# A change to a kernel

A Trainium2 kernel in raw Bass. Each change is traced through the code before it is run; then its result is given, and at the end why.

## The inputs

From the reference program:

~~~python
D_MODEL = 1024
BATCH = 1
SEQ = 512
DEPTH = 2
N_MIXERS = 2
EPS = 1e-6
ATTN_HEADS = 16
ATTN_KV_HEADS = 4
ATTN_HEAD_DIM = D_MODEL // ATTN_HEADS
ATTN_GROUP = ATTN_HEADS // ATTN_KV_HEADS
WINDOW = 128
BLOCK = 128
ROPE_THETA = 500000.0
ROPE_DIM = ATTN_HEAD_DIM // 4
Q_W = ATTN_HEADS * ATTN_HEAD_DIM
KV_W = ATTN_KV_HEADS * ATTN_HEAD_DIM
MEM_LEN = 256
MEM_HEADS = 4
MEM_HEAD_DIM = 128
MEM_W = MEM_HEADS * MEM_HEAD_DIM
LRU_WIDTH = D_MODEL
LRU_BLOCKS = 8
LRU_BLOCK_DIM = LRU_WIDTH // LRU_BLOCKS
LRU_C = 8.0
CONV_WIDTH = 4
CONV_LEFT = (CONV_WIDTH - 1) // 2
ATTN_IN_W = Q_W + 2 * KV_W + MEM_W
LRU_IN_W = 2 * LRU_WIDTH + MEM_W
MIX_OUT_W = Q_W + MEM_W
D_FF = 4 * D_MODEL
NEG = -1e30
GRID_W = 64
WIN_H_MAX = 8
WIN_W = 16
COL_BLOCK = 16
COL_SLAB = 32
NA_HEADS = 8
NA_HEAD_DIM = 64
NA_WIDTH = NA_HEADS * NA_HEAD_DIM
GLA_HEADS = 4
GLA_DK = 64
GLA_DV = 128
GLA_QK_WIDTH = GLA_HEADS * GLA_DK
GLA_V_WIDTH = GLA_HEADS * GLA_DV
GLA_GATE_RANK = 16
GLA_TAU = 16.0
def setup_inputs(seed=0):
    out = dict(first_inputs(seed))
    for name, value in second_inputs(seed + 1).items():
        if name != "x":
            out[name + "_2"] = value
    return out
def setup_inputs(seed=0):
    import zlib
    import numpy as np
    out = dict(_drawn_inputs(seed))
    spreads = {}
    factors = {'mem_norm': 7.019,
     'attn_sinks': 8.0,
     'lru_ba': 36.867,
     'lru_bx': 8.0,
     'ffn1_norm_2': 4.528,
     'na_rpb_2': 3.245,
     'na_gain_2': 16.299,
     'gla_gain_2': 27.004,
     'ffn2_norm_2': 6.389,
     'b_gate_f_2': 2.939,
     'b_gate_b_2': 2.746}
    for name, (base, spread) in spreads.items():
        noise = np.random.default_rng([zlib.crc32(name.encode()), seed]).standard_normal(out[name].shape)
        drawn = base * np.exp(spread * noise) if base else spread * noise
        out[name] = __import__('jax').numpy.asarray(drawn.astype(out[name].dtype))
    for name, factor in factors.items():
        out[name] = (out[name] * factor).astype(out[name].dtype)
    return out
~~~

## The kernel

This version passes the check below. Parts that the changes do not touch are left out, as marked.

~~~python
import itertools
import math
import numpy as np
import concourse.bass as bass
from concourse import mybir
F32 = mybir.dt.float32
F32R = mybir.dt.float32r
I32 = mybir.dt.int32
U8 = mybir.dt.uint8
ALU = mybir.AluOpType
ACT = mybir.ActivationFunctionType
AX_X = mybir.AxisListType.X
P = 128
D = 1024
DT = D // P
S = 512
SB = S // P
# ... lines 18 to 30 left out
GLA_HEADS, GLA_DK, GLA_DV = 4, 64, 128
# ... lines 32 to 37 left out
for _name, _w in (("mem_norm", DT), ("norm", 12 * DT), ("conv_w", DT * CONV), ("conv_b", DT), ("ba", 2 * DT),
                  ("bx", 2 * DT), ("lam", 2 * DT), ("b_gate", DEPTH * 4), ("gla_gain", DEPTH), ("na_gain", DEPTH * 4),
# ... lines 40 to 56 left out
        self.last = last
def plan():
    ph = []
    norm = 0
    for l in range(DEPTH):
        if l == 0:
            ph.append(Phase("in1_0", "proj", 8, 16, 2, norm=norm, layer=0))
# ... lines 64 to 77 left out
    for l in range(DEPTH):
        for f in range(2):
# ... lines 80 to 84 left out
            if f == 0:
                ph.append(Phase(f"in2_{l}", "proj", 12, 16, 2, norm=norm, layer=2 + l))
# ... lines 87 to 89 left out
    at = dict(slab=0, hid=0, swi=0)
    for p in ph:
        p.at = dict(at)
# ... lines 93 to 112 left out
MEM_SPLITS = {1: 2, 4: 3, 9: 4, 10: 5, 12: 6, 13: 7, 16: 8, 17: 9}
OUT_FILL = {17: (0, 0, 4), 18: (0, 4, 8), 19: (1, 0, 4)}
STEPS = [256, 128] + LEVELS
NSTEP = len(STEPS)
# ... lines 117 to 123 stand in the diff
    if H == 128:
        return [((2 * d + m) * P, (2 * m + d) * P, (2 * m + 1 - d) * P, P) for d in range(2) for m in range(2)]
    return [(m * 256, (m + 2 * d) * P, (2 - 2 * d) * P, 256) for m in range(2)]
def program(nc, a, out):
    def sem(name):
        return nc.alloc_semaphore(name)
    base = 16512
    KB = 1024
    def at(name, shape, dt, off):
        return nc.alloc_sbuf_tensor_at(name, [P] + shape, dt, offset=base + off)
    o_x, o_xg, o_raw, o_spl, o_mem, o_big, o_const = (0, 16 * KB, 48 * KB, 64 * KB, 96 * KB, 112 * KB, 192 * KB)
# ... lines 135 to 151 left out
    proj = at("proj", [24, S], F32, o_big)
# ... lines 153 to 160 left out
    mixG_hi = at("mixG_hi", [4, S], F32R, o_big + 64 * KB)
    mixG_lo = at("mixG_lo", [4, S], F32R, o_big + 72 * KB)
# ... lines 163 to 168 left out
    vtok_w = at("vtok_w", [SB, WIN_KV * WIN_D], F32, o_big + 20 * KB)
# ... lines 170 to 187 left out
    gsum = at("gsum", [2, 2, S], F32, o_big + 16 * KB)
    att = at("att", [GLA_HEADS, SB * SB, P], F32, o_xg)
    fac = at("fac", [2, 2, 2, S], F32, o_big)
    dec = at("dec", [2, 2, 2, S], F32, o_big + 64 * KB)
# ... lines 192 to 198 stand in the diff
    l_e = at("l_e", [2, 2, S], F32, o_big + 70 * KB)
    c = [o_const]
    def const(name, shape, dt=F32):
        size = int(np.prod(shape)) * mybir.dt.size(dt)
        t = at(name, shape, dt, c[0])
        c[0] += (size + 31) // 32 * 32
        return t
    ident = const("ident", [P])
    ones = const("ones", [P])
    vec = const("vec", [NVEC])
    r_bc = const("r_bc", [S])
    l_y = at("l_y", [2, S], F32, c[0])
    ssq = const("ssq", [S])
    sq = const("sq", [S])
    l_w = at("l_w", [2, S], F32, c[0])
    tmp = const("tmp", [2, S])
    win_mask = const("win_mask", [3 * P])
    na_mask = const("na_mask", [3, SLAB_C])
    wgate = const("wgate", [256])
    mx = const("mx", [4])
    nmx = const("nmx", [2, 4])
    smx = const("smx", [2, 4])
    esink = const("esink", [2, 4])
    rowsum = const("rowsum", [2, 4])
    den = const("den", [4])
    rec = const("rec", [4])
    nss = const("nss", [1])
    nvar = const("nvar", [1])
    npow = const("npow", [1])
    neg_half = const("neg_half", [1])
    eps_c = const("eps_c", [1])
    eps2_c = const("eps2_c", [1])
# ... lines 231 to 236 stand in the diff
    mem_rms = sq[:, 0:MEM]
    mid_sq, mid_ss = tmp[:, 0, :], tmp[:, 1, :]
    ps = nc.alloc_psum_tensor("ps", [P, 8, BANK], F32)
# ... lines 240 to 249 left out
    evac = sem("evac")
# ... lines 251 to 323 left out
    a_read = sem("a_read")
    go_psum = sem("go_psum")
    gsq_done = sem("gsq_done")
# ... lines 327 to 332 stand in the diff
    lam_e = sem("lam_e")
    wg_in = [sem(f"wg_in{n}") for n in range(5)]
    cv0 = sem("cv0")
# ... lines 336 to 369 left out
    g_step = sem("g_step")
    gy_ready = sem("gy_ready")
# ... lines 372 to 378 left out
    def window_units():
        us = []
        for pair, half, b in itertools.product(range(2), range(2), range(SB)):
            u = Unit()
            kbs = [k for k in (b - 1, b, b + 1) if 0 <= k < SB]
# ... lines 384 to 386 left out
            u.q = [proj[g * WIN_D:(g + 1) * WIN_D, pair * 4 + i, b * P:(b + 1) * P] for g, i in heads]
            u.k = [proj[g * WIN_D:(g + 1) * WIN_D, 8 + pair, k0:k0 + u.nk * P] for g, i in heads]
            u.mask = win_mask[:, (kbs[0] - b + 1) * P:(kbs[0] - b + 1 + u.nk) * P]\
                .unsqueeze(1).to_broadcast([P, 2, u.nk * P])
            u.scale = WIN_D ** -0.5
# ... lines 392 to 400 left out
    def memory_units(l):
# ... lines 402 to 404 left out
        for b, h0 in itertools.product(range(SB), range(0, MEM_HEADS, nh)):
            u = Unit()
            u.nk, u.d, u.kind, u.layer, u.nh = MEM // P, MEM_D, "memory", l, nh
            u.q = [proj[:, q0 + h0 + i, b * P:(b + 1) * P] for i in range(nh)]
            u.k = [mk[l][:, h0 + i, :] for i in range(nh)]
            u.mask, u.scale = None, MEM_D ** -0.5
# ... lines 411 to 418 left out
    def near_units(l):
        us = []
        for j in range(NCB):
            c0 = j * CB + NA_OFF[j]
            for half in range(2):
# ... lines 424 to 426 left out
                for h in (half * 4 + i for i in NEAR_ORDER):
                    lo = NA_D * (h % 2)
                    u.q.append(proj[lo:lo + NA_D, h // 2, j * P:(j + 1) * P])
                    u.k.append(proj[lo:lo + NA_D, 4 + h // 2, :].rearrange("p (r c) -> p r c", c=COLS)
                               [:, :, c0:c0 + SLAB_C])
                u.mask = bias_n[:, j % 2, half * 4:half * 4 + 4, :]
                u.scale = NA_D ** -0.5
# ... lines 434 to 497 left out
    def _(sp):
# ... lines 499 to 506 left out
        sp.dma_start(ident[:], a["ident"]).then_inc(const_in, 16)
        sp.dma_start(na_mask[:], a["na_mask"]).then_inc(const_in, 16)
        for p in PHASES:
            w = p.tiles * P
            if p.name == "in1_1":
                sp.wait_ge(o_psum, SECTIONS["window"][-1].n + 1)
                sp.dma_start(wg_lru[:], a["gates"][:, 0:4].rearrange("p n w -> p n w")).then_inc(wg_in[0], 16)
                for j in range(p.slabs):
# ... lines 515 to 517 left out
                    if 5 <= j < 9:
                        sp.wait_ge(g_mm, j - 4)
                        sp.dma_start(wg_lru[:, j - 5, :], a["gates"][:, j - 1]).then_inc(wg_in[j - 4], 16)
# ... lines 521 to 531 left out
    def _(pool):
# ... lines 533 to 544 left out
        def squares(n, wait, own=DT):
# ... lines 546 to 625 left out
        def exponents(l):
            pool.wait_ge(gs_done, l + 1)
            pool.wait_ge(o_psum, SECTIONS[f"near{l}"][-1].n + 1)
            for s, H in enumerate(STEPS):
# ... lines 630 to 632 left out
                for part in range(2):
                    for f in range(2):
                        to = dec[:, s % 2, part, f, :].rearrange("p (n u h) -> p n u h", u=2, h=H)
                        for u in range(2):
                            d = 1 - (part + u) % 2
                            sums = gsum[:, d, f, :]
# ... lines 639 to 644 left out
        for p in PHASES:
            if p.name == "out1_1":
                n = gained(MIX_NEXT)
                squares(n, lambda m: pool.wait_ge(evac, 3 * m + half_out(0, 0)), 4)
                for b in range(4):
                    pool.wait_ge(half_sq, b + 1)
                    pool.wait_ge(ssq_ready, 4 + b + DT * n)
                    pool.tensor_tensor(ssq[:], ssq[:], tmp[:, b % 2, :], ALU.add).then_inc(ssq_ready, 1)
# ... lines 653 to 666 left out
    def _(pe):
        def token_rms(n):
# ... lines 669 to 671 left out
            if n == 0:
                pe.matmul(ps[:, 7, :], ones[:], x_sq[:, 0, :], start=True, stop=True).then_inc(ss_mm, 1)
            elif n == gained(MID + 1):
                pe.wait_ge(mid_ss_ready, DT)
                pe.matmul(ps[:, 6, :], ones[:], mid_ss, start=True, stop=True).then_inc(mid_mm, 1)
                pe.matmul(ps[:, 7, :], ones[:], ssq[:], start=True, stop=False)
                pe.matmul(ps[:, 7, :], eps_ones[:], mid_ss, start=False, stop=True).then_inc(ss_mm, 1)
            else:
                pe.matmul(ps[:, 7, :], ones[:], ssq[:], start=True, stop=True).then_inc(ss_mm, 1)
        def memory_sums():
            pe.wait_ge(mem_sq_done, 1)
            pe.matmul(ps[:, 6, 0:MEM], ones[:], mem_sq[:, 0, :], start=True, stop=True).then_inc(mem_ss, 1)
# ... lines 684 to 697 left out
        def product(p, src, ready=None, base_ready=0, rms=None, late=None):
            s0 = p.at["slab"]
            def slab(i, q, between=None):
# ... lines 701 to 706 left out
                for b, k in order:
                    if ready is not None:
                        pe.wait_ge(ready, base_ready + k + 1)
                    if late is not None and k >= 4:
                        pe.wait_ge(gy_ready, late + k - 3)
# ... lines 712 to 800 left out
        def weigh(u):
            pe.wait_ge(pt_ready, u.n + 1)
            if u.n:
                pe.wait_ge(o_ready, u.n)
            for i in range(u.nh):
                for kb in range(u.nk):
                    last = pe.matmul(ps[:, u.o_bank, u.o_col + i * u.d:u.o_col + (i + 1) * u.d],
                                     turned(u)[:, kb, i * P:(i + 1) * P], u.v[kb][i], start=(kb == 0), stop=(kb == u.nk - 1))
            last.then_inc(o_psum, 1)
# ... lines 810 to 901 left out
        def mixer():
# ... lines 903 to 918 left out
            def gates(n):
                pe.wait_ge(wg_in[max(0, n - 3)], 16)
                pe.wait_ge(conv_done, n + 1)
                if n == 0:
                    pe.wait_ge(ss_rt, gained(MIX_NORM) + 1)
                else:
                    pe.wait_ge(gate_read, n)
                for g in range(4):
                    last = pe.matmul(ps[:, 4 + g, :], wg_lru[:, n % 4, g * P:(g + 1) * P], xc[:, n % 3, :],
                                     start=True, stop=True)
                last.then_inc(g_mm, 1)
# ... lines 930 to 947 left out
            for n in range(DT):
                gates(n)
# ... lines 950 to 956 left out
            for n, u in enumerate(M1):
# ... lines 958 to 964 left out
                weigh(u)
# ... lines 966 to 980 left out
        def gla_prep(l):
# ... lines 982 to 989 left out
            for b in range(SB):
                for h in range(4):
                    last = pe.transpose(ps[:, b, h * P:(h + 1) * P], proj[:, 16 + h, b * P:(b + 1) * P], ident[:])
            last.then_inc(vt_psum, 1)
        def gla(l):
            pe.wait_ge(gprep, l + 1)
            for hd in range(GLA_HEADS):
                f, lo = hd // 2, GLA_DK * (hd % 2)
                for b in range(SB):
                    last = pe.matmul(ps[:, hd, b * P:(b + 1) * P], proj[lo:lo + GLA_DK, 14 + f, b * P:(b + 1) * P],
                                     proj[lo:lo + GLA_DK, 12 + f, b * P:(b + 1) * P], start=True, stop=True)
            last.then_inc(a_psum, 1)
            for j, (s, d) in enumerate(PRODUCTS):
# ... lines 1003 to 1007 left out
                for hd in range(GLA_HEADS):
                    lo = GLA_DK * (hd % 2)
                    queries, keys = (fac[lo:lo + GLA_DK, s % 2, part, hd // 2, :] for part in range(2))
                    for c0, s0, t0, w in level_products(STEPS[s], d):
                        last = pe.matmul(ps[:, 4 * (j % 2) + hd, c0:c0 + w], keys[:, s0:s0 + P],
# ... lines 1013 to 1033 stand in the diff
            if p.kind == "memory":
                continue
            elif p.name == "in1_0":
                first_projection(p)
                attention(SECTIONS["window"])
            elif p.kind == "proj":
# ... lines 1040 to 1055 left out
            elif p.kind == "resid" and p.src == "mix":
                if p.layer == 0:
                    src = lambda k: (mixA_hi[:, k, :], mixA_lo[:, k, :])
                else:
                    src = lambda k: ((mixN_hi[:, k, :], mixN_lo[:, k, :]) if k < 4 else
                                     (mixG_hi[:, k - 4, :], mixG_lo[:, k - 4, :]))
                product(p, src, late=GLA_HEADS * (p.layer - 2) if p.layer >= 2 else None)
# ... lines 1063 to 1069 left out
    def _(act):
        def split_high(s, q, w, i=0, stride=0):
# ... lines 1072 to 1074 left out
            act.activation(w_hi[:, q, 0:w], w_raw[:, q, 0:w], ACT.Copy).then_inc(hi_done, 1)
# ... lines 1076 to 1098 left out
        def epilogue(p):
            s0 = p.at["slab"]
            def relu2(i, q):
                for b in range(2):
                    j = 4 * i + (2 * q + b)
                    act.wait_ge(hval, j + (p.at["hid"] + 1))
                    act.activation(pick(hid_hi, j), tmp[:, b, :], ACT.Copy).then_inc(hid_h, 1)
            def swiglu(i, q):
                j = 2 * i + q
                act.wait_ge(evac, 2 * Q * i + (EV0 + Q * (s0 + q) + 2))
                act.activation(tmp[:, 0, :], tmp[:, 0, :], ACT.Silu).then_inc(silu_done, 1)
                act.wait_ge(hval, j + (p.at["hid"] + 1))
                act.activation(pick(hid_hi, j), tmp[:, 1, :], ACT.Copy).then_inc(hid_h, 1)
            def resid(i, q):
                if not p.last or p.next_norm == NORMS - 1:
                    return
                for b in range(p.blocks):
# ... lines 1116 to 1119 left out
                    act.activation(pick(xg_hi, m), pick(x, m), ACT.Copy, scale=g).then_inc(xg_h, 1)
# ... lines 1121 to 1123 left out
            return {"relu2": relu2, "swiglu": swiglu, "resid": resid,
                    "proj": proj_done if p.name == "in1_0" else lambda i, q: None}[p.kind]
        def rms(n):
            act.wait_ge(ss_mm, gained(n) + 1)
            act.activation(r_bc[:], ps[:, 7, :], ACT.Sqrt, bias=(eps2_c if n == MID + 1 else eps_c)[:],
                           scale=1.0 / D).then_inc(ss_rt, 1)
            if n == MID + 1:
                act.wait_ge(mid_mm, 1)
                act.activation(sq[:], ps[:, 6, :], ACT.Sqrt, bias=eps_c[:], scale=1.0 / D).then_inc(mid_rt, 1)
        def memory_high():
            for k in range(DT):
                act.wait_ge(mem_g, k + 1)
                act.activation(mem_hi[:, k, :], mem_raw[:, k, :], ACT.Copy).then_inc(mem_h, 1)
        def first_tables(slab):
            if slab == 0:
                act.wait_ge(lam_s1, 1)
                act.activation(lam_s[:, 1, :], lam_s[:, 0, :], ACT.Exp, scale=-1.0).then_inc(lam_e, 1)
            if slab == 2:
                act.wait_ge(mem_ss, 1)
                act.activation(mem_rms, ps[:, 6, 0:MEM], ACT.Sqrt, bias=eps_c[:], scale=1.0 / D).then_inc(mem_rt, 1)
# ... lines 1144 to 1151 left out
        def exponentials(u, n):
# ... lines 1153 to 1156 left out
            for i in range(u.nh):
                last = act.activation(s_[:, i, :], s_[:, i, :], ACT.Exp, bias=nmx[:, u.n % 2, i:i + 1],
# ... lines 1159 to 1163 left out
        def take_turned(u, n):
# ... lines 1165 to 1167 left out
            act.activation(turned(u), turned_ps(u), ACT.Copy).then_inc(pt_ready, 1)
        def attention(us):
            if us is not SECTIONS["window"]:
                exponentials(us[0], 0)
            for n, u in enumerate(us):
# ... lines 1173 to 1178 left out
                if u.kind == "near" and u.last:
# ... lines 1180 to 1182 left out
                    act.activation(sq[:], tmp[:, u.f % 2, :], ACT.Square, accum_out=nss[:]).then_inc(nss_done, 1)
        def values(dsts, n0):
            for n, dst in enumerate(dsts):
                act.wait_ge(vt_psum, n0 + n + 1)
                act.activation(dst, ps[:, 4 + n % 2, :], ACT.Copy).then_inc(vt_ready, 1)
        def mixer():
# ... lines 1189 to 1191 left out
            def first_tap(n):
                act.wait_ge(evac, mixed_in(n))
                if n >= 3:
                    act.wait_ge(v_done, n - 2)
                    act.wait_ge(g_mm, n - 2)
                act.activation(xc[:, n % 3, :], proj[:, n, :], ACT.Identity, bias=v("conv_b", n),
                               scale=v("conv_w", 4 * n + 1)).then_inc(cv0, 1)
            def gelu_square(n):
                act.wait_ge(evac, mixed_in(8 + n))
                if n >= 2:
# ... lines 1202 to 1208 stand in the diff
                act.wait_ge(g_mm, n + 1)
                for g in range(4):
                    dst = (l_t, l_v)[g % 2][:, h, g // 2, :]
                    last = act.activation(dst, ps[:, 4 + g, :], ACT.Tanh, bias=hb[:, 4 * n + g:4 * n + g + 1], scale=0.5)
                last.then_inc(gate_read, 1)
                act.wait_ge(gate_read, n + 1)
                for d in range(2):
                    c = DT * d + n
                    act.activation(l_e[:, h, d, :], l_t[:, h, d, :], ACT.Exp, bias=lam[:, 5, c:c + 1],
                                   scale=lam[:, 5, c:c + 1]).then_inc(te_e, 1)
                act.wait_ge(te_e, 2 * (n + 1))
                for d in range(2):
                    c = DT * d + n
# ... lines 1222 to 1227 stand in the diff
            def gelu_tanh(n):
                y = l_y[:, n % 2, :]
                act.wait_ge(gelu_in, n + 1)
                act.activation(y, y, ACT.Tanh, scale=math.sqrt(2 / math.pi)).then_inc(gelu_done, 1)
            def root(n):
                act.wait_ge(sqrt_in, n + 1)
                act.activation(l_t[:, n % 2], l_t[:, n % 2], ACT.Sqrt).then_inc(sqrt_done, 1)
            def high(n):
                act.wait_ge(y_done, n + 1)
                act.activation(mixL_hi[:, n, :], l_y[:, n % 2, :], ACT.Copy).then_inc(y_hi, 1)
            def next_high(h, b):
                m = 4 * h + b
                act.wait_ge(evac, half_out(h, b))
                if h:
                    if b >= 2:
                        act.wait_ge(ssq_ready, DT * gained(MIX_NEXT) + 3 + b)
                    act.activation(tmp[:, b % 2, :], x[:, m, :], ACT.Square).then_inc(half_sq, 1)
                act.activation(xg_hi[:, m, :], x[:, m, :], ACT.Copy, scale=v("norm", DT * MIX_NEXT + m)).then_inc(xg_h, 1)
            rms(MIX_NORM)
            act.wait_ge(lam_ready, 1)
            first_tap(0)
            split(MIX_IN + 2)
# ... lines 1250 to 1268 stand in the diff
                if n + 1 < len(M1):
                    exponentials(M1[n + 1], n + 1)
                take_turned(u, n)
# ... lines 1272 to 1280 left out
        def gla_prep(p, l):
# ... lines 1282 to 1284 left out
            act.activation(gl[:], gl[:], ACT.Exp, scale=-1.0).then_inc(ga_done, 1)
            act.wait_ge(ga_done, 2 * l + 2)
            act.activation(gl[:], gl[:], ACT.Ln, bias=1.0).then_inc(gl_done, 1)
            wait_all_dense(act, p.at["slab"] + p.slabs)
            act.wait_ge(vt_psum, NVT[f"gla{l}"] + 1)
            act.activation(vtok_g[:], ps[:, 0:4, :], ACT.Copy).then_inc(vt_ready, 1)
            act.activation(proj[:, 20:24, :], proj[:, 20:24, :], ACT.Silu)
            act.activation(proj[:, 12:14, :], proj[:, 12:14, :], ACT.Copy, scale=GLA_DK ** -0.5).then_inc(gprep, 1)
        def gla(l):
            for s in range(NSTEP):
# ... lines 1295 to 1322 stand in the diff
            high(2)
            high(3)
        act.wait_ge(setup, 3)
        act.wait_ge(vec_in, 16)
        for q in range(2):
            act.wait_ge(x_in[q], 16)
            for m in range(4 * q, 4 * q + 4):
                act.activation(xg_hi[:, m, :], x[:, m, :], ACT.Copy, scale=v("norm", m)).then_inc(xg_h, 1)
            split_high(q, q, SLAB_T * P)
        for k in range(DT):
            act.activation(x_sq[:, k, :], x[:, k, :], ACT.Square).then_inc(xsq_done, 1)
        for n, p in enumerate(PHASES):
# ... lines 1335 to 1338 left out
            if p.kind == "proj" or (p.kind in ("relu2", "swiglu") and p.group == 0):
# ... lines 1340 to 1348 left out
            if p.kind == "proj" and p.layer == 0:
                attention(SECTIONS["window"])
            elif p.kind == "proj" and p.layer >= 2:
# ... lines 1352 to 1356 left out
            if p.kind == "swiglu" and p.group == 0 and p.name in ("up2_0_0_0", "up2_1_0_0"):
                act.wait_ge(cw_in, 16 * (int(p.name[4]) + 1))
                act.activation(codew_hi[:], codew_raw[:], ACT.Copy).then_inc(cw_hi_done, 1)
        act.wait_ge(evac, EV0 + Q * TOTAL["slab"])
        act.wait_ge(hid_ready, TOTAL["hid"])
        act.activation(tmp[:, 0, :], x[:, DT - 1, :], ACT.Square).then_inc(end_sq, 1)
        act.wait_ge(ss_mm, gained(NORMS - 1) + 1)
        act.activation(den[:].unsqueeze(2), ps[:, 4:8, 0:1], ACT.Sqrt, bias=eps_c[:], scale=1.0 / D).then_inc(end_rt, 1)
    @blk.vector
    def _(dve):
# ... lines 1367 to 1392 left out
        def epilogue(p):
# ... lines 1394 to 1398 left out
            def scaled(i, q):
                for b in range(2):
                    j = 4 * i + (p.tile0 + 2 * q + b)
                    block_done(i, q, b)
                    if p.layer >= 2 and isinstance(i, int) and i == 0:
                        shape = dict(j=NCB, c=CB)
                        dve.tensor_tensor(proj[:, j, :].rearrange("p (j r c) -> p r j c", r=ROWS, **shape),
# ... lines 1406 to 1408 left out
                    else:
                        dve.tensor_tensor(pick(proj, j), ps[:, 2 * q + b, :], r_bc[:], ALU.mult)\
                            .then_inc(evac, Q // 2)
            def first_scaled(i, q):
                j, us = 2 * i + q, SECTIONS["window"]
                bank = 6 if j == p.slabs - 1 else 2 * q
                for b in range(2):
                    block_done(i, q, b)
                    dve.tensor_tensor(proj[:, IN_TILES[j] + b, :], ps[:, bank + b, :], r_bc[:], ALU.mult)\
# ... lines 1418 to 1425 left out
            def relu2(i, q):
                buffers_free(i, q)
                for b in range(2):
                    block_done(i, q, b)
                    dve.tensor_tensor(tmp[:, b, :], ps[:, 2 * q + b, :], r_bc[:], ALU.mult).then_inc(evac, Q // 2)
                for b in range(2):
                    read(i, q, b)
                    dve.scalar_tensor_tensor(out=tmp[:, b, :], in0=tmp[:, b, :], scalar=0.0, in1=tmp[:, b, :],
                                             op0=ALU.max, op1=ALU.mult).then_inc(hval, 1)
                for b in range(2):
                    j = 4 * i + (2 * q + b)
                    dve.wait_ge(hid_h, j + (p.at["hid"] + 1))
                    dve.tensor_tensor(pick(hid_lo, j), tmp[:, b, :], pick(hid_hi, j).bitcast(F32), ALU.subtract)\
                        .then_inc(hid_ready, 1)
            def swiglu(i, q):
                j = 2 * i + q
                buffers_free(i, q)
                for b in range(2):
                    block_done(i, q, b)
                    dve.tensor_tensor(tmp[:, b, :], ps[:, 2 * q + b, :], r_bc[:], ALU.mult).then_inc(evac, Q // 2)
                read(i, q, 1)
                dve.wait_ge(silu_done, j + (p.at["swi"] + 1))
                dve.tensor_tensor(tmp[:, 1, :], tmp[:, 0, :], tmp[:, 1, :], ALU.mult).then_inc(hval, 1)
# ... lines 1449 to 1469 left out
        def rms(n):
            dve.wait_ge(ss_rt, gained(n) + 1)
            dve.reciprocal(r_bc[:], r_bc[:]).then_inc(r_ready, 1)
            dve.wait_ge(r_ready, gained(n) + 1)
        def middle_norm(slab):
            if slab == 1:
                dve.wait_ge(mid_rt, 1)
                dve.reciprocal(sq[:], sq[:]).then_inc(mid_r, 1)
# ... lines 1478 to 1482 left out
        def memory_gains():
            dve.wait_ge(mem_rt, 1)
            dve.reciprocal(mem_rms, mem_rms).then_inc(mem_r, 1)
# ... lines 1486 to 1547 left out
        def back(u):
            dve.wait_ge(exp_done, u.n + 1)
            if u.kind == "window":
# ... lines 1551 to 1554 left out
                dve.reciprocal(rec[:], den[:]).then_inc(rec_done, 1)
            else:
                dve.reciprocal(rec[:, 0:u.nh], rowsum[:, u.n % 2, 0:u.nh]).then_inc(rec_done, 1)
            dve.wait_ge(rec_done, u.n + 1)
            dve.wait_ge(o_psum, u.n + 1)
            dve.tensor_tensor(out_sb(u).rearrange("p (h d) -> p h d", h=u.nh),
                              ps[:, u.o_bank, u.o_col:u.o_col + u.nh * u.d].rearrange("p (h d) -> p h d", h=u.nh),
                              rec[:, 0:u.nh].unsqueeze(2).to_broadcast([P, u.nh, u.d]), ALU.mult).then_inc(o_ready, 1)
# ... lines 1563 to 1606 left out
        def rope_tables(n):
            def link(ins):
                rope_n[0] += 1
                ins.then_inc(rope_step, 1)
                dve.wait_ge(rope_step, rope_n[0])
# ... lines 1612 to 1626 left out
            for cc in (c2, c3):
                link(dve.scalar_tensor_tensor(out=r, in0=rope_k[:], scalar=-cc, in1=r, op0=ALU.mult, op1=ALU.add))
            if n:
                link(dve.tensor_scalar(r, r, math.pi / 2, None, ALU.add))
            dve.tensor_scalar(r, r, 3.1415925, -3.1415925, ALU.min, ALU.max).then_inc(rope_arg, 1)
        def rope(n):
            tile = proj[:, ROPE_TILES[n], :]
# ... lines 1634 to 1636 left out
            dve.tensor_tensor(tmp[:, n % 2, :], ps[:, 4 + n % 2, :], rope_sin[:], ALU.mult).then_inc(rope_t, 1)
# ... lines 1638 to 1640 left out
            dve.tensor_tensor(tile, tile, tmp[:, n % 2, :], ALU.add).then_inc(rope_done, 1)
        def lam_tables():
            n = [0]
            def link(ins):
                n[0] += 1
                ins.then_inc(lam_st, 1)
                dve.wait_ge(lam_st, n[0])
# ... lines 1648 to 1650 left out
            link(dve.tensor_scalar(z, e, 2.0, None, ALU.add))
            link(dve.reciprocal(z, z))
            link(dve.tensor_tensor(z, z, e, ALU.mult))
            link(dve.tensor_tensor(z2, z, z, ALU.mult))
            link(dve.tensor_scalar(s, z2, 1 / 17, 1 / 15, ALU.mult, ALU.add))
            for k in (13, 11, 9, 7, 5, 3, 1):
                link(dve.tensor_tensor(s, s, z2, ALU.mult))
                link(dve.tensor_scalar(s, s, 1 / k, None, ALU.add))
            link(dve.tensor_tensor(s, s, z, ALU.mult))
            link(dve.tensor_scalar(q, lam, -1.0, 0.0, ALU.mult, ALU.max))
            link(dve.scalar_tensor_tensor(out=z, in0=s, scalar=2.0, in1=q, op0=ALU.mult, op1=ALU.add))
            link(dve.tensor_scalar(s, z, 4.0, None, ALU.mult))
            dve.tensor_scalar(q, z, -4.0, None, ALU.mult).then_inc(lam_ready, 1)
        def mixer():
            n_ = [0]
            def link(ins):
                n_[0] += 1
                ins.then_inc(lr_v, 1)
                dve.wait_ge(lr_v, n_[0])
            def split(s):
                split_low(s, s % 2, SLAB_T * P)
            def read(s, bank, tile):
                for b in range(2):
                    dve.wait_ge(mm_done, Q * s + Q // 2 * (b + 1))
                    dve.tensor_tensor(proj[:, tile + b, :], ps[:, bank + b, :], r_bc[:], ALU.mult)\
# ... lines 1676 to 1678 left out
            def conv(n):
                x0 = proj[:, n, :]
                dve.wait_ge(cv0, n + 1)
                taps = ((0, slice(1, S), slice(0, S - 1)), (2, slice(0, S - 1), slice(1, S)),
                        (3, slice(0, S - 2), slice(2, S)))
                for tap, to, frm in taps:
                    ins = dve.scalar_tensor_tensor(out=xc[:, n % 3, to], in0=x0[:, frm],
                                                   scalar=v("conv_w", 4 * n + tap), in1=xc[:, n % 3, to],
                                                   op0=ALU.mult, op1=ALU.add)
                    if tap == 3:
                        ins.then_inc(conv_done, 1)
                    else:
                        link(ins)
            def inputs(n):
                vv = l_v[:, n % 2]
                dve.wait_ge(conv_done, n + 1)
                dve.wait_ge(gate_read, n + 1)
                dve.scalar_tensor_tensor(out=vv, in0=vv, scalar=1.0,
                                         in1=xc[:, n % 3, :].unsqueeze(1).to_broadcast([P, 2, S]),
                                         op0=ALU.add, op1=ALU.mult).then_inc(v_done, 1)
# ... lines 1699 to 1703 left out
            def gelu_argument(n):
                y = l_y[:, n % 2, :]
                dve.wait_ge(gelu_step, n + 1)
                dve.scalar_tensor_tensor(out=y, in0=y, scalar=1.0, in1=proj[:, 8 + n, :], op0=ALU.add, op1=ALU.mult)\
                    .then_inc(gelu_in, 1)
            def gelu_gate(n):
                y = l_y[:, n % 2, :]
                dve.wait_ge(gelu_done, n + 1)
                dve.scalar_tensor_tensor(out=y, in0=y, scalar=1.0, in1=proj[:, 8 + n, :], op0=ALU.add, op1=ALU.mult)\
                    .then_inc(gg_done, 1)
            def recur(n):
                vv, aa = l_v[:, n % 2], l_e[:, n % 2]
                dve.wait_ge(v_done, n + 1)
                dve.wait_ge(sqrt_done, n + 1)
                link(dve.tensor_tensor(vv, vv, l_t[:, n % 2], ALU.mult))
                dve.tensor_tensor_scan(vv[:, 0, :], aa[:, 0, :], vv[:, 0, :], 0.0, ALU.mult, ALU.add)
                dve.tensor_tensor_scan(vv[:, 1, ::-1], aa[:, 1, ::-1], vv[:, 1, ::-1], 0.0, ALU.mult, ALU.add)\
                    .then_inc(h_done, 1)
# ... lines 1722 to 1730 left out
            def low(n):
                dve.wait_ge(y_hi, n + 1)
                dve.tensor_tensor(mixL_lo[:, n, :], l_y[:, n % 2, :], mixL_hi[:, n, :].bitcast(F32), ALU.subtract)\
                    .then_inc(y_ready, 1)
# ... lines 1735 to 1745 left out
            inward(0)
            conv(0)
            split(MIX_IN + 2)
# ... lines 1749 to 1769 stand in the diff
            for n, u in enumerate(M1):
                if n + 2 < len(M1):
                    front(M1[n + 2], n + 2)
# ... lines 1773 to 1791 left out
        def gla_prep(l):
# ... lines 1793 to 1800 left out
            dve.memset(gsum[:, 1, :, 0:1], 0.0).then_inc(g_step, 1)
            dve.wait_ge(g_step, GLINK * l + 1)
            dve.wait_ge(ga_done, 2 * l + 1)
            dve.tensor_scalar(gy[:], gy[:], 0.0, None, ALU.min).then_inc(g_step, 1)
            dve.wait_ge(g_step, GLINK * l + 2)
            dve.wait_ge(gl_done, l + 1)
            for f in range(2):
                dve.tensor_tensor_scan(gsum[:, 0, f, :], gy[:, 0, f, :], gl[:, 0, f, :], 0.0, ALU.add, ALU.subtract)
                last = dve.tensor_tensor_scan(gsum[:, 1, f, 1:S], gy[:, 1, f, 0:S - 1], gl[:, 1, f, 0:S - 1], 0.0,
                                              ALU.add, ALU.subtract)
# ... lines 1811 to 1821 stand in the diff
                    dve.wait_ge(a_psum, NPROD * l + LAST_OF[s - 2] + 1)
                dve.tensor_tensor(fac[:, s % 2].rearrange("p a f s -> p (a f) s"), proj[:, 12:16, :],
                                  dec[:, s % 2].rearrange("p a f s -> p (a f) s"), ALU.mult).then_inc(fac_ready, 1)
            def place(j):
# ... lines 1826 to 1828 left out
                if j == 0:
                    last = dve.tensor_copy(att[:, :, 0:16:5, :], src.rearrange("p h (b t) -> p h b t", b=SB))
                elif d is not None:
                    i0 = 2 if d == 0 else 8
                    for hd in range(GLA_HEADS):
# ... lines 1834 to 1840 left out
                else:
                    m = gla_mask[:, LEVELS.index(STEPS[s]), :].unsqueeze(1).to_broadcast([P, SB, P])
                    for hd in range(GLA_HEADS):
                        last = dve.copy_predicated(att[:, hd, 0:16:5, :], m,
                                                   src[:, hd, :].rearrange("p (b t) -> p b t", b=SB))
# ... lines 1846 to 1851 left out
            for j in range(1, NPROD):
                s = PRODUCTS[j][0]
                if made < min(s + 1, NSTEP - 1):
# ... lines 1855 to 1878 stand in the diff
        dve.memset(mx[:], 0.0).then_inc(evac, EV0)
        dve.wait_ge(vec_in, 16)
        both = v("norm", DT * (MID + 1), DT)
# ... lines 1882 to 1902 left out
        for p in PHASES:
# ... lines 1904 to 1909 left out
            if p.kind == "proj" or (p.kind in ("relu2", "swiglu") and p.group == 0):
# ... lines 1911 to 1920 left out
            else:
                each_slab(p, epilogue(p), 1 if p.kind == "proj" and p.layer >= 2 or p.name == "out1_0" else 0)
            if p.kind == "proj" and p.layer == 0:
                attention(SECTIONS["window"])
            elif p.kind == "proj" and p.layer >= 2:
# ... lines 1926 to 1937 left out
        dve.reciprocal(rec[:], den[:]).then_inc(end_r, 1)
# ... lines 1939 to 1951 left out
def layout(i):
# ... lines 1953 to 1973 left out
    put("gla_gain", feature_tiles(f["gla_gain_2"]))
# ... lines 1975 to 1983 left out
    a["ident"] = np.eye(P, dtype=np.float32)
# ... lines 1985 to 2060 left out
~~~

## The check

Each version is built for the chip and then run in the instruction-level simulator with its race detector on. The run must end, and the outputs must be finite and agree with the reference within bounds. A version can fail by a data race, a semaphore race, a deadlock, NaN or inf, wrong values, a read of memory that it has not written, or a refusal by the build. The simulator fills memory that was never written with NaN and refuses most reads of bytes that still belong to an earlier tile.

## Change 1, to the kernel above

~~~diff
--- before.py
+++ after.py
@@ -117,7 +117,7 @@
 PRODUCTS = [(None, None), (0, 0), (0, 1)] + [(s, None) for s in range(1, NSTEP)]
 NPROD = len(PRODUCTS)
 LAST_OF = [max(j for j, (t, _) in enumerate(PRODUCTS) if t == s) for s in range(NSTEP)]
-GLINK = 10
+GLINK = 2
 def level_products(H, d):
     if H <= 64:
         return [(b * P, b * P, b * P, P) for b in range(SB)]
@@ -192,7 +192,8 @@
     vtok_g = at("vtok_g", [SB, GLA_HEADS * GLA_DV], F32, o_big + 32 * KB)
     gy = at("gy", [2, 2, S], F32, o_big + 48 * KB)
     gl = at("gl", [2, 2, S], F32, o_big + 56 * KB)
-    gfin = at("gfin", [2, 2, S], F32, o_big)
+    gfin = at("gfin", [GLA_HEADS, S], F32, o_big)
+    gsq = at("gsq", [GLA_HEADS, S], F32, o_big + 8 * KB)
     xc = at("xc", [3, S], F32, o_big + 64 * KB)
     l_t = at("l_t", [2, 2, S], F32, o_big + 48 * KB)
     l_v = at("l_v", [2, 2, S], F32, o_big + 56 * KB)
@@ -231,6 +232,9 @@
     nsink = const("nsink", [WIN_HEADS])
     lam_s = const("lam_s", [6, 2 * DT])
     hb = const("hb", [4 * DT])
+    grms = const("grms", [2, SB])
+    ginv = const("ginv", [2, SB])
+    warm = const("warm", [1])
     assert base + c[0] <= 229344, c[0]
     def v(name, i=0, n=1):
         return vec[:, VEC[name] + i:VEC[name] + i + n]
@@ -327,6 +331,8 @@
     gss_psum = sem("gss_psum")
     grt_done = sem("grt_done")
     gr_done = sem("gr_done")
+    gr_mm = sem("gr_mm")
+    gy_raw = sem("gy_raw")
     gy_hi = sem("gy_hi")
     gyn_done = sem("gyn_done")
     lam_s1 = sem("lam_s1")
@@ -1013,21 +1019,42 @@
                                          queries[:, t0:t0 + w], start=True, stop=True)
                 last.then_inc(a_psum, 1)
             pe.wait_ge(a_read, NPROD * (l + 1))
-            def sums(hd):
-                pe.wait_ge(gsq_done, 4 * l + hd + 1)
-                if hd >= 2:
-                    pe.wait_ge(grt_done, 4 * l + hd - 1)
-                pe.matmul(ps[:, 2 + hd % 2, :], ones[:], tmp[:, hd % 2, :], start=True, stop=True)\
-                    .then_inc(gss_psum, 1)
-            for hd in range(GLA_HEADS):
+            def weigh(hd):
                 for s in range(SB):
                     last = pe.matmul(ps[:, 4 + hd, :], vtok_g[:, s, hd * P:(hd + 1) * P],
                                      att[:, hd, s * SB:(s + 1) * SB, :].rearrange("p b t -> p (b t)"),
                                      start=(s == 0), stop=(s == SB - 1))
                 last.then_inc(go_psum, 1)
-                if hd:
-                    sums(hd - 1)
-            sums(GLA_HEADS - 1)
+            def sums(hd):
+                n = 4 * l + hd
+                pe.wait_ge(gsq_done, n + 1)
+                if hd >= 2:
+                    pe.wait_ge(grt_done, n - 1)
+                for b in range(SB):
+                    last = pe.matmul(ps[:, 2 + hd % 2, b:b + 1], gsq[:, hd, b * P:(b + 1) * P], ones[:, 0:1],
+                                     start=True, stop=True)
+                last.then_inc(gss_psum, 1)
+            def spread(hd):
+                n = 4 * l + hd
+                pe.wait_ge(gr_done, n + 1)
+                if hd >= 2:
+                    pe.wait_ge(gyn_done, n - 1)
+                for b in range(SB):
+                    last = pe.matmul(ps[:, hd % 2, b * P:(b + 1) * P],
+                                     ginv[:, hd % 2, b:b + 1].to_broadcast([P, P]), ident[:], start=True, stop=True)
+                last.then_inc(gr_mm, 1)
+            weigh(0)
+            weigh(1)
+            sums(0)
+            weigh(2)
+            spread(0)
+            sums(1)
+            weigh(3)
+            spread(1)
+            sums(2)
+            sums(3)
+            spread(2)
+            spread(3)
         pe.wait_ge(setup, 3)
         for p in PHASES:
             s1 = p.at["slab"] + p.slabs
@@ -1202,7 +1229,7 @@
                     act.wait_ge(y_ready, n - 1)
                 act.activation(l_y[:, n % 2, :], proj[:, 8 + n, :], ACT.Square, scale=math.sqrt(0.044715))\
                     .then_inc(gelu_step, 1)
-            def gates(n):
+            def gates(n, with_square):
                 h = n % 2
                 if n >= 2:
                     act.wait_ge(y_done, n - 1)
@@ -1222,6 +1249,8 @@
                     last = act.activation(l_t[:, h, d, :], l_t[:, h, d, :], ACT.Tanh, bias=lam[:, 4, c:c + 1],
                                           scale=lam[:, 4, c:c + 1])
                 last.then_inc(te_done, 1)
+                if with_square:
+                    gelu_square(n - 1)
                 if n:
                     act.wait_ge(sqrt_in, n)
                 act.activation(l_w[:], l_e[:, h], ACT.Square).then_inc(a2_done, 1)
@@ -1250,19 +1279,20 @@
             first_tap(1)
             split(MIX_IN + 3)
             first_tap(2)
-            gates(0)
+            gates(0, False)
             root(0)
             for n in range(DT):
-                gelu_square(n)
                 split(MIX_IN + n + 4)
-                if n + 3 < DT:
-                    first_tap(n + 3)
                 if n + 1 < DT:
-                    gates(n + 1)
+                    gates(n + 1, True)
+                else:
+                    gelu_square(n)
                 gelu_tanh(n)
                 if n + 1 < DT:
                     root(n + 1)
                 high(n)
+                if n + 3 < DT:
+                    first_tap(n + 3)
             split(MIX_O + 2)
             exponentials(M1[0], 0)
             for n, u in enumerate(M1):
@@ -1295,28 +1325,26 @@
                 act.wait_ge(diff_done, NSTEP * l + s + 1)
                 act.activation(dec[:, s % 2], dec[:, s % 2], ACT.Exp, scale=1.0 / GLA_TAU).then_inc(dec_done, 1)
             def squares(hd):
-                n = 4 * l + hd
-                act.wait_ge(go_psum, n + 1)
-                if hd >= 2:
-                    act.wait_ge(gss_psum, n - 1)
-                act.activation(tmp[:, hd % 2, :], ps[:, 4 + hd, :], ACT.Square).then_inc(gsq_done, 1)
+                act.wait_ge(go_psum, 4 * l + hd + 1)
+                act.activation(gsq[:, hd, :], ps[:, 4 + hd, :], ACT.Square).then_inc(gsq_done, 1)
             def root(hd):
                 n = 4 * l + hd
                 act.wait_ge(gss_psum, n + 1)
                 if hd >= 2:
-                    act.wait_ge(gyn_done, n - 1)
-                act.activation(gfin[:, 0, hd % 2, :], ps[:, 2 + hd % 2, :], ACT.Sqrt, bias=eps_c[:],
+                    act.wait_ge(gr_done, n - 1)
+                act.activation(grms[:, hd % 2, :], ps[:, 2 + hd % 2, 0:SB], ACT.Sqrt, bias=eps_c[:],
                                scale=1.0 / GLA_DV).then_inc(grt_done, 1)
             def high(hd):
                 act.wait_ge(gyn_done, 4 * l + hd + 1)
-                act.activation(mixG_hi[:, hd, :], gfin[:, 1, hd % 2, :], ACT.Copy).then_inc(gy_hi, 1)
+                act.activation(mixG_hi[:, hd, :], gfin[:, hd, :], ACT.Copy).then_inc(gy_hi, 1)
+            act.activation(warm[:], eps_c[:], ACT.Sqrt)
             squares(0)
             squares(1)
             root(0)
             squares(2)
             root(1)
+            high(0)
             squares(3)
-            high(0)
             root(2)
             high(1)
             root(3)
@@ -1749,21 +1777,26 @@
             inward(1)
             conv(1)
             split(MIX_IN + 3)
-            conv(2)
             inputs(0)
             decays(0)
             for n in range(DT):
-                recur(n)
+                if n + 1 < DT:
+                    recur(n)
                 inward(n + 2)
                 split(MIX_IN + n + 4)
+                if n + 1 < DT:
+                    inputs(n + 1)
+                if n + 2 < DT:
+                    conv(n + 2)
+                if n:
+                    low(n - 1)
                 gelu_argument(n)
                 if n + 1 < DT:
-                    inputs(n + 1)
                     decays(n + 1)
+                else:
+                    recur(n)
                 output(n)
-                if n + 3 < DT:
-                    conv(n + 3)
-                low(n)
+            low(DT - 1)
             split(MIX_O + 2)
             front(M1[0], 0)
             front(M1[1], 1)
@@ -1811,11 +1844,6 @@
             last.then_inc(gs_done, 1)
             dve.wait_ge(gs_done, l + 1)
         def gla(l):
-            link_n = [GLINK * l + 2]
-            def link(ins):
-                link_n[0] += 1
-                ins.then_inc(g_step, 1)
-                dve.wait_ge(g_step, link_n[0])
             def factors(s):
                 dve.wait_ge(dec_done, NSTEP * l + s + 1)
                 if s >= 2:
@@ -1855,24 +1883,42 @@
                     made += 1
                     factors(made)
                 place(j)
+            def gated(hd):
+                dve.wait_ge(gsq_done, 4 * l + hd + 1)
+                dve.scalar_tensor_tensor(out=gfin[:, hd, :], in0=ps[:, 4 + hd, :], scalar=v("gla_gain", l),
+                                         in1=proj[:, 20 + hd, :], op0=ALU.mult, op1=ALU.mult).then_inc(gy_raw, 1)
+            def inverse(hd):
+                n = 4 * l + hd
+                dve.wait_ge(grt_done, n + 1)
+                if hd >= 2:
+                    dve.wait_ge(gr_mm, n - 1)
+                dve.reciprocal(ginv[:, hd % 2, :], grms[:, hd % 2, :]).then_inc(gr_done, 1)
+            def scale(hd):
+                n = 4 * l + hd
+                dve.wait_ge(gr_mm, n + 1)
+                dve.wait_ge(gy_raw, n + 1)
+                dve.tensor_tensor(gfin[:, hd, :], gfin[:, hd, :], ps[:, hd % 2, :], ALU.mult).then_inc(gyn_done, 1)
             def low(hd):
-                dve.wait_ge(gy_hi, 4 * l + hd + 1)
-                dve.tensor_tensor(mixG_lo[:, hd, :], gfin[:, 1, hd % 2, :], mixG_hi[:, hd, :].bitcast(F32),
+                n = 4 * l + hd
+                dve.wait_ge(gy_hi, n + 1)
+                dve.tensor_tensor(mixG_lo[:, hd, :], gfin[:, hd, :], mixG_hi[:, hd, :].bitcast(F32),
                                   ALU.subtract).then_inc(gy_ready, 1)
-                dve.wait_ge(gy_ready, 4 * l + hd + 1)
-            for hd in range(GLA_HEADS):
-                n = 4 * l + hd
-                r, y = gfin[:, 0, hd % 2, :], gfin[:, 1, hd % 2, :]
-                dve.wait_ge(gsq_done, n + 1)
-                link(dve.scalar_tensor_tensor(out=y, in0=ps[:, 4 + hd, :], scalar=v("gla_gain", l),
-                                              in1=proj[:, 20 + hd, :], op0=ALU.mult, op1=ALU.mult))
-                dve.wait_ge(grt_done, n + 1)
-                link(dve.reciprocal(r, r))
-                dve.tensor_tensor(y, y, r, ALU.mult).then_inc(gyn_done, 1)
-                dve.wait_ge(gyn_done, n + 1)
-                if hd:
-                    low(hd - 1)
-            low(GLA_HEADS - 1)
+            gated(0)
+            gated(1)
+            inverse(0)
+            gated(2)
+            scale(0)
+            inverse(1)
+            low(0)
+            gated(3)
+            scale(1)
+            inverse(2)
+            low(1)
+            inverse(3)
+            scale(2)
+            low(2)
+            scale(3)
+            low(3)
         dve.memset(ones[:], 1.0).then_inc(setup, 1)
         dve.memset(eps_c[:], EPS).then_inc(setup, 1)
         dve.memset(eps2_c[:], EPS * EPS).then_inc(setup, 1)
~~~

### Trace

1. Hunks in order.
- `GLINK` goes from 10 to 2 (`g_step` values).
- `gfin` becomes [4,S] at o_big+0..8 KB. New `gsq` [4,S] is at o_big+8..16 KB.
- Consts `grms`, `ginv` and `warm` are added. Semaphores `gr_mm` and `gy_raw` are added.
- PE `gla` tail: `weigh`, `sums` (banks 2,3, columns 0..3) and a new `spread` (banks 0,1).
- ACT mixer: `gelu_square` moves into `gates`, and `first_tap` moves to the loop end.
- ACT `gla`: `squares` goes to `gsq`, `root` to `grms`, `high` reads `gfin[:, hd]`, and a `warm` Sqrt is added.
- DVE mixer: `conv`, `inputs`, `low` and `recur` are reordered.
- DVE `gla`: the link helper goes; `gated`, `inverse`, `scale` and `low` come in.

2. `g_step`. Per layer, `gla_prep` increments once at the memset and once at the min. The removed links were two per head, so 2+8=10 before and 2 now. The waits `GLINK * l + 1` and `+ 2` give 1,2 and then 3,4. The count agrees.

3. Space. `gfin` and `gsq` fill 0..16 KB, exactly the bytes of `fac`. Does either write come before the last `fac` read? PE runs `pe.wait_ge(a_read, NPROD * (l + 1))` before `weigh`, ACT `squares` waits `go_psum`, and DVE `gated` waits `gsq_done`. All product reads are over. `vtok_g` at 32..40, `proj` 20..23 at 40..48 and `mixG` at 64..80 KB are disjoint. The consts grow by 96 bytes; the total cannot be formed from the printed lines.

4. Arithmetic of the new norm. `sums` has lhsT = `gsq` block [128 features, 128 tokens] and rhs = `ones[:, 0:1]`, so token p of block b gets its feature sum in column b. Each column's start clears written bits over the bank, not data, and nothing accumulates later. `root` gives [P,4]. `spread` has lhsT[k,m]=ginv[k] and rhs=ident, so out[m,n]=ginv[n]: the per-token factor on every partition. Values are right. Operands are fp32 SBUF in and PSUM out, and `scale` has only one PSUM input.

5. Same-engine pairs on DVE. `scale` reads `gfin` after `gy_raw` n+1. `low` reads it after `gy_hi`, which follows `gyn_done`. `inverse(2)` rewrites `ginv[0]` after `gr_mm` 4l+1, which is `spread(0)`. ACT `root(2)` rewrites `grms[0]` after `gr_done` 4l+1, which is `inverse(0)`. Each is closed by its own wait. The removed final wait on `gy_ready` is not needed in the new tail: `gfin` now has one slot per head, which no later head rewrites.

6. Deadlock in the tail, l=0. PE does `weigh` 0 and 1; ACT squares 0 and 1; PE `sums(0)`, `weigh(2)`; ACT `root(0)`, `squares(2)`; DVE `gated` 0, 1, `inverse(0)`, `gated(2)`. PE `spread(0)`, `sums(1)`, `weigh(3)`; DVE `scale(0)`; ACT `root(1)`, `high(0)`, `squares(3)`. DVE `inverse(1)`, `low(0)`, `gated(3)`; PE `spread(1)`, `sums(2)`, `sums(3)`; DVE `scale(1)`; ACT `root(2)`, `high(1)`, `root(3)`; DVE `inverse(2)`, `low(1)`, `inverse(3)`. PE `spread` 2 and 3; DVE and ACT finish. No cycle.

7. Bank reuse inside the tail. `sums(2)` rewrites bank 2 after `grt_done` 4l+1, and `spread(2)` rewrites bank 0 after `gyn_done` 4l+1. `gated` reads bank 4+hd after ACT's `gsq_done`, so those two readers never share the bank at once.

8. Mixer reorder. Trip n=0 on DVE: `recur(0)`, `inward(2)`, split, `inputs(1)` (needs `gate_read` 2), `conv(2)` (`cv0` 3, from the pre-loop), `gelu_argument(0)`, `decays(1)`, `output(0)`. ACT: split, `gates(1)` containing `gelu_square(0)`, tanh, `root(1)`, `high(0)`, `first_tap(3)` (`v_done` 1, `g_mm` 1). PE `gates(1)` needs `conv(1)`, done before the loop. Trip 3: `gelu_square(3)` waits `y_ready` 2, which is `low(1)`, issued in DVE trip 2. `conv(5)` needs `first_tap(5)`, ACT trip 2. Trip 7: ACT calls `gelu_square(7)` directly; DVE does `low(6)`, `gelu_argument(7)`, `recur(7)`, `output(7)`, `low(7)`. `root(7)` ran in ACT trip 6. The PE filler slabs between gates are left out, so whether `inward(n+2)` ever stands ahead of a needed `conv` is open; printed lines show no cycle.

9. After the tail, what holds back PE's next write to banks 0 and 1? The last PE waits are `gr_done` 4l+4 and `gyn_done` 4l+2 in `spread(3)`. The latter covers `scale(0)` and `scale(1)` only, of the four. Still to come on DVE are `scale(2)`, reading `ps[:, 0, :]`, and `scale(3)`, reading `ps[:, 1, :]`.

10. The next PE work is `product(p, src, late=GLA_HEADS * (p.layer - 2) ...)`. Its wait is `if late is not None and k >= 4: pe.wait_ge(gy_ready, late + k - 3)`. Tiles k=0..3 read `mixN` and are deliberately not held by the GLA result. The first matmul of the out phase can therefore write its bank while `scale(2)` or `scale(3)` is reading.

11. Which bank is that? The printed `scaled`, `relu2` and `swiglu` epilogues read `ps[:, 2 * q + b, :]`, so the out phase's first slab, q=0, is likely on banks 0 and 1; the resid lines are left out. A cross-check from the version before: after its last PE wait (`grt_done` 4l+2), ACT `root(2)`, `root(3)` could still read banks 2, 3, and DVE could still read bank 7. Only banks 0 and 1 were free of tail readers, consistent with an early slab there. The second slab on banks 2,3 comes after k=7 has waited all four `gy_ready`. `spread` now puts late reads on just those free banks.

12. Could timing or another wait close it? `gr_done` 4 comes from `inverse(3)`, which precedes `scale(2)` on DVE, so it does not help. `scale(3)` cannot start before `gr_mm` 4l+4, the increment after which PE proceeds straight to the product. Weight-ready waits concern other engines' earlier work. A left-out wait on `gyn_done` or `gy_ready` at phase entry would close it, but the `late` parameter would then have no purpose. The Trainium skill's PSUM page says a TensorE write and a VectorE read on one bank and quadrant collide without arbitration.

13. Weighing. The norm arithmetic, `g_step` count, tail order and SBUF reuse hold. The mixer reorder appears sound with some lines unseen. The one open hole is the out product's k=0 write to bank 0 or 1 against `scale(2)`/`scale(3)`, with no printed ordering. The forecast is a data race on PSUM, with the reservation that the resid bank choice and phase-entry waits are left out.

Verdict before the run: it fails with a data race (chance of passing: 32 in 100).

### Result

The version failed with a data race.

~~~text
PsumBankConflict: PSUM bank conflict (core 0): PE WRITE(ps) and the earlier DVE READ(ps) both use PSUM bank 0, partitions 0-31, and nothing orders them: the earlier instruction is DVE instruction #1235 and engine PE is only synchronized with DVE instructions through #1234.
Prior Instruction I-15860 : DVE TensorTensor wait:S[gy_raw]>=3 out=[dt.float32@gfin_112_set+1024:[[2048, 128], [1, 512]]] in=[dt.float32@gfin_112_set+1024:[[2048, 128], [1, 512]], dt.float32@ps_set:[[4096, 128], [1, 512]]] op=AluOpType.mult  update:S[gyn_done]++1
Current Instruction I-7354 :  PE Matmult wait:S[evac]>=620 out=[dt.float32@ps_set:[[4096, 128], [1, 512]]] in=[dt.float32r@mixN_hi_75_set:[[2048, 128], [1, 512]], dt.float32r@w_hi_53_set:[[4096, 128], [1, 128]]] start_tensor_calc=True stop_tensor_calc=False tile_size=(128, 128) tile_position=(0, 0) 
~~~

## Trying a fix

Steps 9 to 12 found it: DVE instruction #1235, the `TensorTensor` waiting `gy_raw` >= 3, is `scale(2)` on bank 0; PE's `mixN_hi` matmul, waiting `evac` >= 620, overwrites it. `spread` needs banks outside 0 and 1; `4 + hd` keeps the early product.

~~~diff
--- before.py
+++ after.py
@@ -1038,8 +1038,7 @@
                 n = 4 * l + hd
                 pe.wait_ge(gr_done, n + 1)
-                if hd >= 2:
-                    pe.wait_ge(gyn_done, n - 1)
+                pe.wait_ge(gy_raw, n + 1)
                 for b in range(SB):
-                    last = pe.matmul(ps[:, hd % 2, b * P:(b + 1) * P],
+                    last = pe.matmul(ps[:, 4 + hd, b * P:(b + 1) * P],
                                      ginv[:, hd % 2, b:b + 1].to_broadcast([P, P]), ident[:], start=True, stop=True)
                 last.then_inc(gr_mm, 1)
@@ -1898,5 +1897,5 @@
                 dve.wait_ge(gr_mm, n + 1)
                 dve.wait_ge(gy_raw, n + 1)
-                dve.tensor_tensor(gfin[:, hd, :], gfin[:, hd, :], ps[:, hd % 2, :], ALU.mult).then_inc(gyn_done, 1)
+                dve.tensor_tensor(gfin[:, hd, :], gfin[:, hd, :], ps[:, 4 + hd, :], ALU.mult).then_inc(gyn_done, 1)
             def low(hd):
                 n = 4 * l + hd
~~~

Each `spread(hd)` overwrites bank `4 + hd` after `gsq_done` and `gy_raw` show both readers finished, and no later head reuses it. Every `gated(hd)` precedes `inverse(hd)`, so the new wait adds no cycle. The passing version left late DVE reads on banks 4 to 7, so the early product likely avoids them. The remaining risk is a left-out line that writes those banks before the last `gy_ready`, or a fault hidden in the unrun rest. Chance of passing: 85 in 100.

The patched version passed the check.

The run confirms the race is gone and the new order closes no cycle; the patched version was not run on a chip. The patch cures the fault: it moves the late reads off banks 0 and 1 and keeps the early product. It gives up the two-bank rotation and takes a `gy_raw` wait in every `spread`. The move and that wait were run only together. That later tiles leave banks 4 to 7 alone is partly inferred from left-out lines.

## Why change 1 failed

The deciding rule is in the message and the Trainium skill's PSUM page: two engines on one bank and quadrant need ordering. Before the change the tail put its sums in banks 2 and 3 and its values in banks 4 to 7, so no tail read touched the banks that the early product writes. By that page a chip does not arbitrate; overlap raises `PSUM_COLLISION` and corrupts reads.

The trace in hindsight. The forecast was right, by the real cause; steps 9 and 10 decided it. One remark in step 12 is false for `gyn_done`: with such a wait at phase entry, `late` would still be needed, because `low(3)` writes its tile of `mixG_lo` only after the last `gyn_done`, and of the two only `gy_ready` covers it. The forecast does not rest on that remark. Step 11 took the out phase's first bank from other epilogues and from the old layout, and step 12 left phase-entry waits open; the message settles both. Step 11's claim about the second slab rests on left-out loop order. Step 8's open doubt about filler slabs is eased by the patched version passing, since the patch leaves the mixer alone.

To carry over. When a change adds late PSUM reads to the tail of a section, list each bank's last reader and check that the next section's first matmul into that bank is ordered after it, also where its tile is deliberately exempt from the ready wait.
